# A change to a kernel

A Trainium2 kernel in raw Bass. Each change is traced through the code before it is run; then its result is given, and at the end why.

## The inputs

From the reference program:

~~~python
D_MODEL = 1024
BATCH = 1
SEQ = 1024
DEPTH = 1
POOL_WINDOWS = (2, 4, 8, 16)
POOL_GROUP = D_MODEL // 8
POOL_WIDTH = POOL_GROUP * len(POOL_WINDOWS)
N_HEADS = 8
HEAD_DIM = 64
ATTN_WIDTH = N_HEADS * HEAD_DIM
KV_LATENT = 128
IDX_HEADS = 8
IDX_DIM = 64
TOPK_MAX = 256
Q_BLOCK = 128
D_FF = 4 * D_MODEL
NUM_BUCKETS = 32
MAX_DISTANCE = 128
MAX_EXACT = NUM_BUCKETS // 2
ALPHA = (2 * DEPTH) ** 0.25
BETA = (8 * DEPTH) ** -0.25
LN_EPS = 1e-5
MIX_WIDTH = POOL_WIDTH + ATTN_WIDTH
SPLIT_SIZES = (POOL_WIDTH, ATTN_WIDTH, KV_LATENT, IDX_HEADS * IDX_DIM, IDX_DIM, IDX_HEADS)
D_IN = sum(SPLIT_SIZES)
SPLIT_POINTS = tuple(int(v) for v in np.cumsum(SPLIT_SIZES)[:-1])
kernel_name = "hymba_pool_dsa_deepnorm_trunk"
_drawn_inputs = setup_inputs
def setup_inputs(seed: int = 0) -> dict:
    key = jax.random.key(seed)
    ks = jax.random.split(key, 20)
    def nrm(k, shape, scale):
        return jax.random.normal(k, shape, jnp.float32) * scale
    L = DEPTH
    return {
        "x": nrm(ks[0], (BATCH, SEQ, D_MODEL), 1.0),
        "emb_ln_g": 1.0 + nrm(ks[1], (D_MODEL,), 0.02),
        "emb_ln_b": nrm(ks[2], (D_MODEL,), 0.02),
        "rel_bias": nrm(ks[3], (NUM_BUCKETS, N_HEADS), 0.5),
        "w_in": nrm(ks[4], (L, D_MODEL, D_IN), D_MODEL ** -0.5),
        "pool_w": nrm(ks[5], (L, len(POOL_WINDOWS), POOL_GROUP, POOL_GROUP), POOL_GROUP ** -0.5),
        "pool_scale": 1.0 + nrm(ks[6], (L, POOL_WIDTH), 0.02),
        "kv_norm_g": 1.0 + nrm(ks[7], (L, KV_LATENT), 0.02),
        "w_uk": nrm(ks[8], (L, KV_LATENT, N_HEADS, HEAD_DIM), KV_LATENT ** -0.5),
        "w_uv": nrm(ks[9], (L, KV_LATENT, N_HEADS, HEAD_DIM), KV_LATENT ** -0.5 * BETA),
        "w_o": nrm(ks[10], (L, MIX_WIDTH, D_MODEL), MIX_WIDTH ** -0.5 * BETA),
        "ln1_g": 1.0 + nrm(ks[11], (L, D_MODEL), 0.02),
        "ln1_b": nrm(ks[12], (L, D_MODEL), 0.02),
        "w_up": nrm(ks[13], (L, D_MODEL, D_FF), D_MODEL ** -0.5),
        "w_down": nrm(ks[14], (L, D_FF, D_MODEL), D_FF ** -0.5 * BETA),
        "ln2_g": 1.0 + nrm(ks[15], (L, D_MODEL), 0.02),
        "ln2_b": nrm(ks[16], (L, D_MODEL), 0.02),
    }
def setup_inputs(seed=0):
    import zlib
    import numpy as np
    out = dict(_drawn_inputs(seed))
    spreads = {}
    factors = {'emb_ln_b': 2.691,
     'rel_bias': 6.246,
     'pool_scale': 8.0,
     'kv_norm_g': 8.0,
     'ln1_g': 2.713,
     'ln1_b': 2.799,
     'ln2_g': 2.853,
     'ln2_b': 2.857}
    for name, (base, spread) in spreads.items():
        noise = np.random.default_rng([zlib.crc32(name.encode()), seed]).standard_normal(out[name].shape)
        drawn = base * np.exp(spread * noise) if base else spread * noise
        out[name] = __import__('jax').numpy.asarray(drawn.astype(out[name].dtype))
    for name, factor in factors.items():
        out[name] = (out[name] * factor).astype(out[name].dtype)
    return out
~~~

## The kernel

This version passes the check below. Parts that the changes do not touch are left out, as marked.

~~~python
from contextlib import ExitStack
import numpy as np
import concourse.bass as bass
from concourse import mybir
F32 = mybir.dt.float32
F32R = mybir.dt.float32r
ALU = mybir.AluOpType
ACT = mybir.ActivationFunctionType
P = 128
S = 1024
D = 1024
KT = D // P
# ... lines 13 to 46 left out
def chunk_uses(c):
    uses = [("ik", c), ("c", c)] + (["wuk", "bias"] if c == 0 else []) + [("iq", c, 0), ("iw", c), ("cR", c)] + [("iq", c, p) for p in (1, 2, 3)] + [("cT", c)]
    return uses + tokens_queries(c)
def tokens_queries(c):
    order = ("u0 u1 u2 po0 u3 po1 q0 po2 q1 po3 q2 q3", "q0 q1 q2 u0 vv0 u1 vv1 u2 vv2 po0 u3 po1 q3 po2 po3")[c]
    return [(name[:-1], 0 if name[:2] == "vv" else c, int(name[-1])) for name in order.split()]
def psum_uses():
    def attention(c):
        out = []
        for step in range(32 * c, 32 * c + 32 + 5):
            out += attention_step(c, step)
        return out[:-1]
    names = ["vecs"] + [("xT", 0, k) for k in range(KT)] + chunk_uses(0)
    names += [("near", n) for n in range(4)] + [("ql", 0, h) for h in range(HEADS)]
    names += [("xT", 1, k) for k in range(KT)] + chunk_uses(1)
    for c in range(2):
        names += [("ql", 1, h) for h in range(HEADS)] if c else []
        names += [("vv", 1, k) for k in range(2, NB)] if c else []
        names += attention(c) + [("proj", c, nh, b) for nh in range(2) for b in range(CB)]
        names += [("x1T", c, half, kp) for half in range(2) for kp in range(KT // 2)]
        names += [("mlp", c, n) for n in range(GROUPS * GT)]
    return names
def block_head(m):
    c, r = divmod(m, 32)
    pair, r = divmod(r, 2 * HEADS)
    return CB * c + 2 * pair + r % 2, r // 2
def attention_step(c, step):
    lo, hi = 32 * c, 32 * c + 32
    out = []
    if step % 2 == 1 and lo <= step - 3 < hi:
        out += [("pv", (step - 3) // 2)]
    if step == 0:
        out += [("vv", 0, 3)]
    if step < hi:
        out += [("tr", step, t) for t in range((block_head(step)[0] + 4) // 4)]
    if step % 4 == 2 and lo <= step - 6 < hi:
        out += [("rT", (step - 6) // 4)]
    return out
LAST_STEP = 32 + 5
LAST_UNIT = ("q", 1, 3)
def layer(nc, x, emb_ln_g, emb_ln_b, rel_bias, w_in, pool_w, pool_scale, kv_norm_g, w_uk, w_uv, w_o,
          ln1_g, ln1_b, w_up, w_down, ln2_g, ln2_b, buckets, spill, bias_rows, out):
    uses = psum_uses()
    G = {name: k for k, name in enumerate(uses)}
    TR = {name: n + 1 for n, name in enumerate(name for name in uses if name[0] == "tr")}
    VALUES = {name: n + 1 for n, name in enumerate(name for name in uses if name[0] == "vv")}
    EV = {name: sum(1 for n in uses[:k + 1] if n[0] not in ("proj", "rT", "pv")) for name, k in G.items()}
    xd = x.rearrange("o (b p) d -> (o b) p d", p=P)
    outd = out.rearrange("o (b p) d -> (o b) p d", p=P)
    spilld = spill.rearrange("(b p) d -> b p d", p=P)
    wind = w_in.rearrange("o (k p) n -> p (o k) n", p=P)
    wod = w_o.rearrange("o (k p) n -> p (o k) n", p=P)
    wupd = w_up.rearrange("o (k p) n -> p (o k) n", p=P)
    wdownd = w_down.rearrange("o (f p) n -> p (o f) n", p=P)
    with ExitStack() as ctx:
        def sb(name, shape, dt=F32):
            return ctx.enter_context(nc.sbuf_tensor(name, shape, dt))
        def sem(name):
            return ctx.enter_context(nc.semaphore(name))
        g_bank = [ctx.enter_context(nc.psum_tensor(f"g_bank{i}", [P, 512], F32)) for i in range(4)]
        wide = [ctx.enter_context(nc.psum_tensor(f"wide{i}", [P, 1024], F32)) for i in range(2)]
        def bank(name):
            if name in (("rT", 7), ("rT", 15)):
                return wide[1][:, 768:1024]
            if name[0] == "x1T" and name[2:] == (0, 3):
                return wide[1][:, 512:1024]
            if name[0] == "x1T" and name[2] == 1 and name[3] < 2:
                return wide[name[3]][:, 0:512]
            return g_bank[G[name] % 4]
        arena_at = -(-nc.sbuf_base // 32) * 32
        sb("arena", [P, (arena_at - nc.sbuf_base + int(116.25 * KB)) // 4])
        def part(name, kb, shape, dt=F32):
            return nc.alloc_sbuf_tensor_at(name, shape, dt, offset=arena_at + int(kb * KB))
        xhi = part("xhi", 0, [P, KT, CHUNK], F32R)
        xlo = part("xlo", 16, [P, KT, CHUNK], F32R)
        probs_hi = [part("probs_hi0", 0, [P, NB, 2, P], F32R), part("probs_hi1", 88.25, [P, NB, 2, P], F32R)]
        probs_lo = [part("probs_lo0", 8, [P, NB, 2, P], F32R), part("probs_lo1", 96.25, [P, NB, 2, P], F32R)]
        logit = part("logit", 16, [P, 2, S])
        mask = part("mask", 24, [P, 2, S])
        qlatT = part("qlatT", 32, [P, HEADS, CHUNK])
        qlat_hi = part("qlat_hi", 32, [P, HEADS, CHUNK], F32R)
        qlat_lo = part("qlat_lo", 48, [P, HEADS, CHUNK], F32R)
        relu_sb = part("relu_sb", 40, [P, 2, S])
        near_up = part("near_up", 32, [P, HEADS, NEAR])
        wuk_raw = part("wuk_raw", 32, [P, HEADS * HD])
        hots = part("hots", 34, [NBUCKET, FWIN])
        bias_row = part("bias_row", 35.5, [HEADS, FWIN])
        vec_rows = part("vec_rows", 37, [21, P])
        hhi = part("hhi", 32, [P, GT, CHUNK], F32R)
        hlo = part("hlo", 48, [P, GT, CHUNK], F32R)
        iq2 = part("iq2", 48, [P, HEADS, CHUNK], F32R)
        att_hi = part("att_hi", 0, [P, 4, CHUNK], F32R)
        att_lo = part("att_lo", 8, [P, 4, CHUNK], F32R)
        pool_hi = part("pool_hi", 16, [P, 4, CHUNK], F32R)
        pool_lo_part = part("pool_lo", 24, [P, 4, CHUNK], F32R)
        att_outT = part("att_outT", 64, [P, 4, CHUNK])
        uT = part("uT", 64, [P, 2, HIST + CHUNK])
        win = part("win", 68.125, [P, 2, HIST + CHUNK])
        pooledT = part("pooledT", 72.25, [P, 2, CHUNK])
        other0 = part("other0", 82.25, [P, 2, 2 * P])
        rec_wide0 = part("rec_wide0", 86.25, [P, 2, 2 * P])
        wuv_raw = part("wuv_raw", 38, [P, HEADS * HD])
        gains = part("gains", 104.25, [P, 2, D])
        latT = part("latT", 112.25, [P, S])
        v_part = [part(f"v_part{n}", kb, [P, D], F32R) for n, kb in enumerate((72, 76, 104.25, 108.25, 112.25))]
        relu_h = part("relu_h", 64, [P, 2, CHUNK])
        h_val = part("h_val", 68, [P, 2, CHUNK])
        y_stage = part("y_stage", 72, [P, CB, 512])
        park_at = ((32, 36, 64, 68, 72, 76, 88.25, 92.25), (32, 36, 40, 44, 48, 52, 56, 60))
        wo_hi = [[part(f"wo_hi{c}{u}", park_at[c][2 * u], [P, D], F32R) for u in range(4)] for c in range(2)]
        wo_lo = [[part(f"wo_lo{c}{u}", park_at[c][2 * u + 1], [P, D], F32R) for u in range(4)] for c in range(2)]
        end_hi = [part(f"end_hi{u}", 4 * u, [P, D], F32R) for u in range(4)]
        end_lo = [part(f"end_lo{u}", 16 + 4 * u, [P, D], F32R) for u in range(4)]
        craw = part("craw", 76.25, [P, CB, LAT])
        squares = part("squares", 78.25, [P, CB, LAT])
        lat_val = part("lat_val", 78.25, [P, CB, LAT])
        val = part("val", 80.25, [P, 2, CHUNK])
        latT_hi = part("latT_hi", 80.25, [P, S], F32R)
        work = part("work", 84.25, [P, S])
        latT_lo = part("latT_lo", 84.25, [P, S], F32R)
        pool_out0 = part("pool_out0", 88.25, [P, 4, CHUNK])
        key_hi = part("key_hi", 96.25, [P, S], F32R)
        key_lo = part("key_lo", 100.25, [P, S], F32R)
        emb_rows_g = part("emb_rows_g", 88.25, [P, 2, D])
        emb_stage = part("emb_stage", 96.25, [P, 2, D])
        rows = sb("rows", [P, CB, D])
        wring = [sb(f"wring{s}", [P, D]) for s in range(4)]
# ... lines 174 to 282 left out
        rec_full = sem("rec_full")
# ... lines 284 to 289 left out
        relu_ready = sem("relu_ready")
        score_added = sem("score_added")
# ... lines 292 to 361 left out
        def _(sp):
# ... lines 363 to 378 left out
            def load_mlp(c):
# ... lines 380 to 382 left out
                for g in range(GROUPS):
                    for j in range(GUNITS):
# ... lines 385 to 392 left out
                        if (g, j) == (0, 8):
                            sp.wait_ge(proj_full, 2 * CB)
                            sp.wait_ge(relu_ready, 48)
# ... lines 396 to 558 left out
        def mlp_lo(eng, c, g, last, before=None):
# ... lines 560 to 572 left out
        def _(pool):
# ... lines 574 to 678 left out
            def lo(*names):
# ... lines 680 to 685 left out
            lo(*units[U[("u", 0, 0)]:U[("q", 0, 2)]])
            inverse_std(EMB1, [0])
            lo(("q", 0, 2))
            inverse_std(EMB1, [1])
            lo(("q", 0, 3))
            inverse_std(EMB1, [2, 3])
            diagonals((2, 3))
            lo(("ik", 1), ("c", 1))
            x_lo(pool, "xT", 1, x_lo_pool)
            lo(("iq", 1, 0), ("iq", 1, 1))
            def ahead(p):
# ... lines 697 to 699 left out
                lo(unit)
# ... lines 701 to 703 left out
            for n, name in enumerate(units[U[("iq", 1, 3)] + 3:U[("wo", 0, 0, 2)]]):
                lo(name)
# ... lines 706 to 708 left out
            lo(*units[U[("wo", 0, 0, 2)]:U[("mlp", 0, 0)]])
            lo(("mlp", 0, 0), ("mlp", 0, 1))
# ... lines 711 to 724 left out
            lo(("wo", 1, 0, 0))
            head_masks(1)
            lo(("wo", 1, 0, 1), ("wo", 1, 0, 2), ("wo", 1, 0, 3))
# ... lines 728 to 735 left out
        def _(dve):
# ... lines 737 to 768 left out
            def add_score(n):
# ... lines 770 to 774 left out
                dve.wait_ge(relu_ready, n + 1)
# ... lines 776 to 832 left out
            def mask_logits(m):
# ... lines 834 to 837 left out
                if m >= 2:
                    i2 = block_head(m - 2)[0]
                    dve.wait_ge(g_full, EV[("tr", m - 2, (i2 + 4) // 4 - 1)])
                nc.vector.tensor_tensor_reduce(logit[:, m % 2, 0:length], wide[m % 2][:, 0:length],
                                               mask[:, m % 2, 0:length], -1.0, -TAKEN, ALU.add, ALU.min,
                                               neg_max[:, m % 2:m % 2 + 1]).then_inc(masked, 1)
            def probabilities_lo(m):
                i = block_head(m)[0]
                for t in range((i + 4) // 4):
                    name = ("tr", m, t)
                    n = min(4, i + 1 - 4 * t)
                    at = slice(4 * t, 4 * t + n)
                    dve.wait_ge(g_evac, EV[name])
                    nc.vector.tensor_tensor(pair_slot(probs_lo, m // 2)[:, at, m % 2, :],
                                            bank(name)[:, 0:n * P].rearrange("p (k q) -> p k q", k=n),
                                            pair_slot(probs_hi, m // 2)[:, at, m % 2, :].bitcast(F32),
                                            ALU.subtract).then_inc(probs_lo_ready, 1)
            def latents_lo(c):
                at = slice(0, CHUNK * (c + 1))
                dve.wait_ge(latT_hi_ready, c + 1)
                nc.vector.tensor_tensor(latT_lo[:, at], latT[:, at], latT_hi[:, at].bitcast(F32), ALU.subtract)\
                    .then_inc(latT_lo_ready, 1)
            def latent_query_lo(h):
                name = ("ql", 1, h)
                dve.wait_ge(g_evac, EV[name])
                nc.vector.scalar_tensor_tensor(out=qlat_lo[:, h, :], in0=bank(name)[:, :], scalar=HD ** -0.5,
                                               in1=qlat_hi[:, h, :].bitcast(F32), op0=ALU.mult, op1=ALU.subtract)\
                    .then_inc(qlat_lo_ready, 1)
            def values_lo(c, k):
                name = ("vv", c, k)
                dve.wait_ge(g_evac, EV[name])
                v = v_pairs(c, k)
                nc.vector.tensor_tensor(v[:, :, 1:3, :], bank(name)[:, :].rearrange("p (a e d) -> p a e d", a=4, e=2),
                                        v[:, :, 0:4:3, :].bitcast(F32), ALU.subtract).then_inc(v_lo_ready, 1)
            def fold(v):
                name = ("pv", v)
                main, other = halves(v)
                dve.wait_ge(pv_full, v + 1)
                if v >= 16:
                    nc.vector.tensor_copy(other_half(v)[main, :], bank(name)[other, 0:2 * P]).then_inc(pv_other, 1)
                dve.wait_ge(pv_other, v + 1)
                nc.vector.tensor_tensor(att_outT[main, v // 2 % 4, pair_tokens(v)], bank(name)[main, 0:2 * P], other_half(v)[main, :],
                                        ALU.add).then_inc(folded, 1)
            def reciprocals(w):
                dve.wait_ge(exp_ready, 4 * w + 4)
                nc.vector.reciprocal(exp_rec[:, w % 2, :], exp_sum[:, w % 2, :]).then_inc(rec_ready, 1)
            def scale_heads(w):
                dve.wait_ge(rec_full, w + 1)
                dve.wait_ge(folded, 2 * w + 2)
                a = att_outT[:, w % 4, pair_tokens(2 * w)]
                nc.vector.tensor_tensor(a, a, bank(("rT", w))[:, 0:2 * P], ALU.mult).then_inc(heads_normed, 1)
            def attention(c):
                for step in range(32 * c, 32 * c + 32 + 5):
                    if step < 32 * c + 32:
                        mask_logits(step)
                    if step == 1:
                        values_lo(0, 3)
                    if c and step == 32:
                        for k in range(2, NB):
                            values_lo(1, k)
                    if 32 * c + 2 <= step < 32 * c + 34:
# ... lines 899 to 905 stand in the diff
                        reciprocals((step - 5) // 4)
                    if step % 4 == 3 and 32 * c <= step - 7 < 32 * c + 32:
                        scale_heads((step - 7) // 4)
                    if step in (32 * c + 32, 32 * c + 33):
                        first = 1 if c and step == 32 * c + 32 else 2 * (step % 2)
                        mix_lo(c, 0, range(first, 2 * (step % 2) + 2))
            def mix_lo(c, n, pieces=range(4)):
                raw, hi_part, lo_part = ((pool_out[c], pool_hi, pool_lo_part), (att_outT, att_hi, att_lo))[n]
                for k in pieces:
                    dve.wait_ge(mix_hi_ready, 8 * c + 4 * n + k + 1)
                    nc.vector.tensor_tensor(lo_part[:, k, :], raw[:, k, :], hi_part[:, k, :].bitcast(F32), ALU.subtract)\
                        .then_inc(mix_lo_ready, 1)
            def x1_norm(c, l, b):
                n = 4 * l + b
                y = rows_of(c)[:, b, :]
                dve.wait_ge(gains_in, 32 * (2 + c))
                dve.wait_ge(stats_ready, n + 1)
                chain(nc.vector.scalar_tensor_tensor(out=y, in0=y, scalar=mean_var[:, n, 0:1], in1=gains[:, 0, :],
                                                     op0=ALU.subtract, op1=ALU.mult))
                dve.wait_ge(rstd_ready, n + 1)
                nc.vector.scalar_tensor_tensor(out=y, in0=y, scalar=rstd[:, n:n + 1], in1=gains[:, 1, :],
                                               op0=ALU.mult, op1=ALU.add).then_inc(x1_rows, 1)
            def add_residual(c, l):
                dve.wait_ge(rows_in, 16 * CB * (c + 1))
                dve.wait_ge(emb_rows, 4 * CB + CB * c)
                for nh, u, b in projection_steps():
                    n = 8 * c + 4 * nh + b
                    if u == 3:
                        dve.wait_ge(proj_full, n + 1)
                        piece = rows_of(c)[:, b, nh * 512:nh * 512 + 512]
                        nc.vector.scalar_tensor_tensor(out=piece, in0=piece, scalar=ALPHA, in1=bank(("proj", c, nh, b))[:, :],
                                                       op0=ALU.mult, op1=ALU.add).then_inc(wo_added, 1)
                        border = nh == 1 and b == CB - 1
                        if border:
                            x1_lo(dve, c, 0, [2])
                        dve.wait_ge(wo_added, n + 1)
                        nc.vector.bn_stats(stats[:, b, 6 * nh:6 * nh + 6], piece).then_inc(bn_ready, 1)
                        if border:
                            x1_lo(dve, c, 0, [3])
                        if nh == 1:
                            dve.wait_ge(bn_ready, n + 1)
                            nc.vector.bn_aggr(mean_var[:, 4 * l + b, :], stats[:, b, :]).then_inc(stats_ready, 1)
                            x1_norm(c, l, b)
                            if b == CB - 2:
                                x1_lo(dve, c, 0, range(2))
                    if c and (nh, u, b) == (0, 2, CB - 1):
                        for piece in range(4):
                            split_lo(dve, ("wo", 1, 1, piece), lo_dve)
                    if c and (nh, u, b) in ((0, 3, CB - 1), (1, 0, 0)):
                        split_lo(dve, ("mlp", 1, nh), lo_dve)
                    for d in dots_after(c, nh, u, b):
                        add_score(d)
                x1_lo(dve, c, 1, range(4))
            def last_products():
                for b in range(CB):
                    dve.wait_ge(y_added, CB + 16 * GROUPS - 8)
                    dve.wait_ge(wide_full, 16 * GROUPS - 8 + b + 1)
                    add_last(0, b)
                    half_statistics(0, b)
                for b in range(CB):
                    dve.wait_ge(wide_full, 16 * GROUPS - 4 + b + 1)
# ... lines 967 to 976 left out
            def add_last(nh, b):
                piece = score[:, b, nh * 512:nh * 512 + 512]
                nc.vector.scalar_tensor_tensor(out=piece, in0=wide[b // 2][:, (b % 2) * 512:(b % 2) * 512 + 512],
# ... lines 980 to 1032 left out
        def _(act):
# ... lines 1034 to 1050 left out
            def hi(name):
# ... lines 1052 to 1064 left out
            hi_of = hi
            def hi_after(name):
                hi(units[U[name] + 2])
# ... lines 1068 to 1104 left out
                            nc.scalar.activation(squares[:, b, :], craw[:, b, :], ACT.Square,
                                                 accum_out=csum[:, CB * c + b:CB * c + b + 1]).then_inc(csum_ready, 1)
                    if p == 2:
                        act.wait_ge(crstd_ready, c + 1)
                        act.wait_ge(csum_ready, CB * c + CB)
                        for b in range(CB):
                            at_b = crstd[:, CB * c + b:CB * c + b + 1]
                            nc.scalar.activation(lat_val[:, b, :], craw[:, b, :], ACT.Copy, scale=at_b).then_inc(lat_ready, 1)
                copy_out(("cT", c), latT[:, c * CHUNK:(c + 1) * CHUNK], bank(("cT", c))[:, :], scale=kv_g)
            def relu_dots(n):
                i = dot_of(n)[0]
                act.wait_ge(dots_full, n + 1)
                if n >= 2:
                    act.wait_ge(score_added, n - 1)
                nc.scalar.activation(relu_sb[:, n % 2, 0:(i + 1) * P], wide[n % 2][:, 0:(i + 1) * P], ACT.Relu)\
                    .then_inc(relu_ready, 1)
            def products(c):
                unit = 0
                for name in tokens_queries(c):
                    n = name[2]
                    if name[0] == "vv":
                        values_hi(0, n)
                        continue
                    if name == ("u", 1, 0):
                        act.wait_ge(iq_lo_ready, 2 * CB)
                        nc.scalar.activation(latT_hi[:, 0:CHUNK], latT[:, 0:CHUNK], ACT.Copy).then_inc(latT_hi_ready, 1)
                    if name[0] == "po":
                        copy_out(name, pool_out[c][:, n, :], bank(name)[:, :], scale=pscale[:, n:n + 1])
                        continue
                    hi_after(name)
                    if name[0] == "q":
                        copy_out(name, qT[:, n, :], bank(name)[:, :])
                    else:
                        if n >= 2:
                            act.wait_ge(pooled_ready, 4 * c + n - 1)
                        copy_out(name, uT[:, n % 2, HIST:HIST + CHUNK], bank(name)[:, :])
                    if c == 0:
                        relu_dots(2 * unit)
                        relu_dots(2 * unit + 1)
                    unit += 1
            def latent_queries(c, heads=range(HEADS)):
                for h in heads:
                    copy_out(("ql", c, h), (qlat_hi if c else qlatT)[:, h, :], bank(("ql", c, h))[:, :], scale=HD ** -0.5)
            def values_hi(c, k):
                copy_out(("vv", c, k), v_pairs(c, k)[:, :, 0:4:3, :],
                         bank(("vv", c, k))[:, :].rearrange("p (a e d) -> p a e d", a=4, e=2))
            def copy_other(v):
                main, other = halves(v)
                act.wait_ge(pv_full, v + 1)
                if v >= 4:
                    act.wait_ge(folded, v - 3)
                nc.scalar.activation(other_half(v)[main, :], bank(("pv", v))[other, 0:2 * P], ACT.Copy).then_inc(pv_other, 1)
            def exps(m):
                i = block_head(m)[0]
                act.wait_ge(masked, m + 1)
                p = logit[:, m % 2, 0:(i + 1) * P]
                nc.scalar.activation(p, p, ACT.Exp, scale=-1.0, bias=neg_max[:, m % 2:m % 2 + 1],
                                     accum_out=exp_sum[:, m // 4 % 2, m % 4:m % 4 + 1]).then_inc(exp_ready, 1)
            def attention(c):
                lo, hi = 32 * c, 32 * c + 32
                exps(lo)
# ... lines 1166 to 1175 stand in the diff
                            act.wait_ge(g_full, EV[("po", 1, 3)])
                            values_hi(0, 3)
                        elif name[0] == "tr":
                            m, t = name[1], name[2]
                            i = block_head(m)[0]
                            n = min(4, i + 1 - 4 * t)
                            if m % 2 == 0 and m >= 4:
                                act.wait_ge(pv_full, m // 2 - 1)
                            copy_out(name, pair_slot(probs_hi, m // 2)[:, 4 * t:4 * t + n, m % 2, :],
                                     ps[:, 0:n * P].rearrange("p (k q) -> p k q", k=n))
                    if step in (hi - 2, hi - 1):
                        pool_mix_hi(c, step % 2)
                    if c and step == hi + 1:
                        hi_of(("wo", 1, 0, 1))
            def pool_mix_hi(c, e):
                act.wait_ge(g_evac, EV[("tr", 32 * c + 30 + e, c)])
                for k in range(2 * e, 2 * e + 2):
                    nc.scalar.activation(pool_hi[:, k, :], pool_out[c][:, k, :], ACT.Copy).then_inc(mix_hi_ready, 1)
            def heads_mix_hi(c):
                act.wait_ge(masked, 32 * c + 32)
                act.wait_ge(heads_normed, 8 * c + 8)
                for k in range(4):
                    nc.scalar.activation(att_hi[:, k, :], att_outT[:, k, :], ACT.Copy).then_inc(mix_hi_ready, 1)
            def x1_hi(c, half, pieces):
                for kp in pieces:
                    name = ("x1T", c, half, kp)
# ... lines 1202 to 1207 stand in the diff
                           (0, 3, 3): [("mlp", c, 0)], (1, 0, 0): [("mlp", c, 1)]}
                for nh, u, b in projection_steps():
# ... lines 1210 to 1216 stand in the diff
                base, evacs, first = G[("mlp", c, 0)], EV[("mlp", c, 0)] + GT * past, U[("mlp", c, 0)] + GUNITS * past
                for j in range(GUNITS):
                    nh, u = divmod(j - GT, 4)
                    if dotted:
                        for d in mlp_dots(j):
                            relu_dots(d)
                    if dotted and j == 4:
                        act.wait_ge(score_added, 48)
                    if j >= GT and u == 3 and not (c == 1 and last):
                        for b in range(CB):
                            n = 8 * (GROUPS * c + past) + 4 * nh + b
                            act.wait_ge(wide_full, g * 8 + (n + 1))
                            act.wait_ge(y_added, g * 8 + (n + 1))
                            nc.scalar.activation(y_stage[:, b, :], wide[b // 2][:, (b % 2) * 512:(b % 2) * 512 + 512],
                                                 ACT.Copy, scale=1.0 / ALPHA).then_inc(y_evac, 1)
                    if last and c == 1 and j >= GUNITS - 6:
                        if j < GUNITS - 2:
                            hi(("mlp", 1, GROUPS * GUNITS - GUNITS + j + 2))
                        continue
                    wait_unit_done(act, c, g, j, past)
                    if not (last and j >= GUNITS - 2):
                        act.wait_ge(ring_in[(first + j + 2) % 4], g * (16 * GUNITS // 4) + arrivals(first + j + 2))
                        nc.scalar.activation(whi[(R[("mlp", c, 0)] + j) % 2][:, :], wring[(first + j + 2) % 4][:, :], ACT.Copy)\
                            .then_inc(hi_ready, 1)
                    elif j == GUNITS - 2:
                        hi(("wo", 1, 0, 0))
                    if j < GT:
                        act.wait_ge(h_lo_ready[c], g * GT + (past * GT + j + 1))
                        nc.scalar.activation(relu_h[:, j % 2, :], g_bank[(base + j) % 4][:, :], ACT.Relu).then_inc(g_evac, 1)
                        act.wait_ge(g_evac, g * GT + (evacs + j))
                        nc.scalar.activation(hhi[:, j, :], relu_h[:, j % 2, :], ACT.Square)
                        nc.scalar.activation(h_val[:, j % 2, :], relu_h[:, j % 2, :], ACT.Square).then_inc(h_ready, 1)
            def mlp_groups(c):
                if c == 0:
                    mlp(0, 0, False, dotted=True)
                with act.Fori(0, GROUPS - 2 + c) as g:
                    mlp(c, g, False, 1 - c)
                mlp(c, GROUPS - 1, True)
            act.sem_inc(y_evac, CB)
            copy_out("vecs", vecs[:, :], bank("vecs")[:, 0:21])
            act.wait_ge(g_evac, EV["vecs"])
            hi(units[0])
            transposed(0, "xT", emb_g, emb_b, x_lo_dve, 0)
            hi(units[1])
            keys_queries(0)
            products(0)
            for n in range(4):
                copy_out(("near", n), near_bias[:, 2 * n:2 * n + 2, :],
                         bank(("near", n))[:, :].rearrange("p (h n) -> p h n", h=2))
            act.wait_ge(score_added, 16)
            latent_queries(0)
            transposed(1, "xT", emb_g, emb_b, x_lo_pool, 0)
            keys_queries(1)
            products(1)
            attention(0)
            output_projection(0)
            nc.scalar.activation(latT_hi[:, :], latT[:, :], ACT.Copy).then_inc(latT_hi_ready, 1)
            mlp_groups(0)
            latent_queries(1)
            act.wait_ge(y_added, CB + 8 * GROUPS)
            act.wait_ge(spilled, 16 * (NB + CB))
# ... lines 1278 to 1281 left out
        def _(pe):
# ... lines 1283 to 1380 left out
            def dot(n):
# ... lines 1382 to 1385 left out
                if n >= 2:
                    pe.wait_ge(relu_ready, n - 1)
                length = (i + 1) * P
                q = iq2[:, h, i % CB * P:i % CB * P + P]
                for k0 in range(0, length, 512):
                    k1 = max(min(length, k0 + 512), k0 + 256)
                    nc.tensor.matmul(wide[n % 2][:, k0:k1], q, key_hi[:, k0:k1], start=True, stop=False)
                    last = nc.tensor.matmul(wide[n % 2][:, k0:k1], q, key_lo[:, k0:k1], start=False, stop=True)
# ... lines 1394 to 1428 left out
            def logits(m):
# ... lines 1430 to 1434 left out
                    pe.wait_ge(masked, m - 1)
                at = slice(i % CB * P, i % CB * P + P)
                for k0 in range(0, length, 512):
                    k1 = min(length, k0 + 512)
                    if i < CB:
                        last = nc.tensor.matmul(wide[m % 2][:, k0:k1], qlatT[:, h, at], latT[:, k0:k1], start=True, stop=True)
                    else:
                        k1 = max(k1, k0 + 256)
                        last = three_passes(wide[m % 2][:, k0:k1], qlat_hi[:, h, at], qlat_lo[:, h, at],
                                            latT_hi[:, k0:k1], latT_lo[:, k0:k1], True, True)
                last.then_inc(logits_full, 1)
            def attention(c):
                lo, hi = 32 * c, 32 * c + 32
                if c == 0:
                    evacuated(("ql", c, 7))
                    pe.wait_ge(relu_ready, 16)
                else:
                    pe.wait_ge(relu_ready, 48)
                    pe.wait_ge(latT_lo_ready, 2)
                logits(lo)
                logits(lo + 1)
                for k in range(2, NB) if c else ():
                    values(1, k)
                for step in range(lo, lo + LAST_STEP):
                    if step + 2 < hi:
                        logits(step + 2)
                    if (c, step) == (0, hi - 1):
                        pe.wait_ge(masked, 31)
                        dot(16)
                    if step == hi + 1:
                        if c == 0:
                            pe.wait_ge(masked, 32)
                            dot(17)
                        pooled_projection(c, 0)
                    if (c, step) == (0, hi + 2):
                        pooled_projection(c, 1)
                    for name in attention_step(c, step):
                        if name[0] == "tr":
                            m, t = name[1], name[2]
                            i = block_head(m)[0]
                            pe.wait_ge(exp_ready, m + 1)
                            transposes(name, [logit[:, m % 2, k * P:(k + 1) * P] for k in range(4 * t, min(4 * t + 4, i + 1))])
                        elif name[0] == "pv":
                            v = name[1]
                            i, h = block_head(2 * v + 1)
                            pe.wait_ge(probs_lo_ready, TR[("tr", 2 * v + 1, (i + 4) // 4 - 1)])
                            pe.wait_ge(v_lo_ready, VALUES[("vv", c, (i, 5 if i < 6 else 7)[c])])
                            if v == 16 * c:
                                pe.wait_ge(cells_zero, 8 * c + 8)
                            free(name)
                            for k in range(i + 1):
                                v_both = v_pairs(c, k)[:, h // 2, 2 * (h % 2):2 * (h % 2) + 2, :].rearrange("p b d -> p (b d)")
                                for tiles in (probs_hi, probs_lo):
                                    last = nc.tensor.matmul(bank(name)[:, 0:2 * P], v_both,
                                                            pair_slot(tiles, v)[:, k, :, :].rearrange("p h q -> p (h q)"),
                                                            start=k == 0 and tiles is probs_hi,
                                                            stop=k == i and tiles is probs_lo)
                            last.then_inc(pv_full, 1)
                        elif name[0] == "vv":
                            values(0, name[2])
                        elif name[0] == "rT":
                            w = name[1]
                            pe.wait_ge(rec_spread, w + 1)
                            free(name)
                            for e in range(2):
                                last = nc.tensor.transpose(bank(name)[:, e * P:e * P + P], rec_rows(w)[:, e * P:e * P + P], ident[:, :])
                            last.then_inc(rec_full, 1)
            def pooled_projection(c, b):
                name = ("wo", c, 0, 0)
                h, l = k_pairs(hi_tile(name)), k_pairs(lo_tile(name))
                at = slice(b * P, b * P + P)
                pe.wait_ge(*LO[name])
                free(("proj", c, 0, b))
                for k in range(2):
                    pe.wait_ge(mix_lo_ready, 8 * c + k + 1)
                    three_passes(bank(("proj", c, 0, b))[:, :], pool_hi[:, k, at], pool_lo_part[:, k, at], h[:, k, :], l[:, k, :],
                                 k == 0, False)
            def output_projection(c):
                pe.wait_ge(masked, 32 * c + 32)
                for nh, u, b in projection_steps():
                    if (nh, u) == (0, 0) and b < 2 - c:
                        continue
                    name = ("wo", c, nh, u)
                    if b == 0:
                        pe.wait_ge(*LO[name])
                    h, l = k_pairs(hi_tile(name)), k_pairs(lo_tile(name))
                    m_hi, m_lo = (pool_hi, pool_lo_part) if u < 2 else (att_hi, att_lo)
                    acc = bank(("proj", c, nh, b))[:, :]
                    at = slice(b * P, b * P + P)
                    if u == 0:
                        free(("proj", c, nh, b))
                    for k in range(2):
                        f = 2 * (u % 2) + k
                        if nh == 0 and b == 0:
                            pe.wait_ge(mix_lo_ready, 8 * c + 2 * u + k + 1)
                        last = three_passes(acc, m_hi[:, f, at], m_lo[:, f, at], h[:, k, :], l[:, k, :],
                                            u == 0 and k == 0, u == 3 and k == 1)
                    if u == 3:
                        last.then_inc(proj_full, 1)
                    elif nh == 0 and b == CB - 1:
                        last.then_inc(wo_used, 1)
                    for d in dots_after(c, nh, u, b):
                        if d == 19:
                            pe.wait_ge(heads_normed, 8)
                        dot(d)
                    if (nh, u, b) == (1, 1, CB - 1):
                        if c == 0:
                            pe.wait_ge(relu_ready, 32)
                        x1_transposes(c, 0, range(4))
                first_units(c, 0)
                x1_transposes(c, 1, range(4))
            def first_units(c, half):
                for j in range(2):
                    name = ("mlp", c, j)
                    pe.wait_ge(*LO[name])
                    out = bank(name)[:, half * 2 * P:half * 2 * P + 2 * P]
                    h, l = k_columns(whi[R[name] % 2]), k_columns(wlo[R[name] % 2])
                    at = slice(half * 2 * P, half * 2 * P + 2 * P)
                    for k in range(KT):
                        if j == 0:
                            x1_ready(c, half, k // 2)
                        if half and c == 0 and k in (2, 5):
                            dot(32 + 2 * j + (k == 5))
                        last = three_passes(out, h[:, k, :], l[:, k, :], xhi[:, k, at], xlo[:, k, at], k == 0, k == KT - 1)
                    if half:
                        last.then_inc(g_full, 1)
            def down_products(c, g, nh, b, u, slot_hi, slot_lo):
                h, l = k_pairs(slot_hi), k_pairs(slot_lo)
                acc = wide[b // 2][:, (b % 2) * 512:(b % 2) * 512 + 512]
                at = slice(b * P, b * P + P)
                for k in range(2):
                    f = 2 * u + k
                    last = three_passes(acc, hhi[:, f, at], hlo[:, f, at], h[:, k, :], l[:, k, :], f == 0, f == GT - 1)
                return last
            def mlp(c, g, last_group, past=0, first=False):
                dotted = first and c == 0
                base, evacs = G[("mlp", c, 0)], EV[("mlp", c, 0)] + GT * past
                sem_lo, lo_base = LO[("mlp", c, 0)]
                lo_base, seen = lo_base + GUNITS * past, GROUPS * c + past
                split = R[("mlp", c, 0)]
                if first:
                    first_units(c, 1)
                for j in range(2 if first else 0, GUNITS - 4 if last_group else GUNITS):
                    pe.wait_ge(sem_lo, g * GUNITS + (lo_base + j))
                    slot = (split + j) % 2
                    if j < GT:
                        pe.wait_ge(g_evac, g * GT + (evacs + j - 4))
                        dots = mlp_dots(j) if dotted else ()
                        column_products(g_bank[(base + j) % 4][:, :], slot, None, dots).then_inc(g_full, 1)
                        continue
                    nh, u = divmod(j - GT, 4)
                    if dotted and j == GT:
                        pe.wait_ge(relu_ready, 48)
                    if nh == 0:
                        pe.wait_ge(h_lo_ready[c], g * GT + (GT * past + 2 * u + 2 + 2))
                    for b in range(CB):
                        if u == 0:
                            pe.wait_ge(y_evac, g * 8 + (8 * seen + 4 * nh + b + 1))
                        last = down_products(c, g, nh, b, u, whi[slot], wlo[slot])
                        if u == 3:
                            last.then_inc(wide_full, 1)
                    if u < 3:
                        last.then_inc(unit_used, 1)
                if last_group:
                    for b in range(CB):
                        pe.wait_ge(y_evac, g * 8 + (8 * GROUPS * c + 4 + b + 1))
                        for u in range(4):
# ... lines 1602 to 1653 left out
~~~

## The check

Each version is built for the chip and then run in the instruction-level simulator with its race detector on. The run must end, and the outputs must be finite and agree with the reference within bounds. A version can fail by a data race, a semaphore race, a deadlock, NaN or inf, wrong values, a read of memory that it has not written, or a refusal by the build. The simulator fills memory that was never written with NaN and refuses most reads of bytes that still belong to an earlier tile.

## Change 1, to the kernel above

~~~diff
--- before.py
+++ after.py
@@ -899,7 +899,7 @@
                         probabilities_lo(step - 2)
                     if c and step == 32 * c + 32:
                         mix_lo(c, 0, [0])
-                    late = 4 if c else 5
+                    late = 4 if c or step >= 30 else 5
                     if step % 2 == late % 2 and 32 * c <= step - late < 32 * c + 32:
                         fold((step - late) // 2)
                     if step % 4 == 1 and 32 * c <= step - 5 < 32 * c + 32:
@@ -1166,10 +1166,12 @@
                 for k in range(2, NB) if c else ():
                     values_hi(1, k)
                 for step in range(lo, lo + LAST_STEP):
-                    if c == 0 and step % 2 == 0 and lo <= step - 4 < hi:
+                    if c == 0 and step % 2 == 0 and 0 <= step - 4 < 26:
                         copy_other((step - 4) // 2)
                     if step + 1 < hi:
                         exps(step + 1)
+                    if c == 0 and step in (29, 31, 33):
+                        copy_other((step - 3) // 2)
                     for name in attention_step(c, step):
                         ps = bank(name)
                         if name[0] == "vv":
@@ -1202,6 +1204,8 @@
                     full(name)
                     nc.scalar.activation(x1_at(xhi, half, kp), x1_bank(name), ACT.Copy).then_inc(g_evac, 1)
             def output_projection(c):
+                for d in (16, 17) if c == 0 else ():
+                    relu_dots(d)
                 heads_mix_hi(c)
                 next_hi = {(0, 0, 3): [("wo", c, 0, 2)], (0, 1, 3): [("wo", c, 0, 3), ("wo", c, 1, 0)],
                            (0, 2, 1): [("wo", c, 1, 1)], (0, 2, 3): [("wo", c, 1, 2)], (0, 3, 1): [("wo", c, 1, 3)],
@@ -1210,7 +1214,8 @@
                     for name in next_hi.get((nh, u, b), []):
                         hi(name)
                     for d in dots_after(c, nh, u, b):
-                        relu_dots(d)
+                        if d >= 18:
+                            relu_dots(d)
                 x1_hi(c, 0, range(4))
                 x1_hi(c, 1, range(4))
             def mlp(c, g, last, past=0, dotted=False):
~~~

### Trace

1. The hunks.
 - DVE `late`: for c=0 it becomes 4 from step 30. Touches `fold`, `folded`, `pv_other`.
 - ACT `copy_other`: even steps are kept only while `0 <= step - 4 < 26`.
 - ACT: `copy_other((step - 3) // 2)` at steps 29, 31, 33, after `exps(step + 1)`.
 - ACT `output_projection(0)`: `relu_dots` 16 and 17 now run before `heads_mix_hi(0)`. Touches `wide[0]`, `wide[1]`, `relu_sb`, `relu_ready`.
 - ACT loop: only d >= 18 remains there.

2. Is any fold lost or doubled? With late=5, steps 5, 7, ..., 29 give v=0..12. With late=4, steps 30, 32, 34 give 13, 14, 15, and step 36 fails `< 32`. That is sixteen folds in order. For c=1 nothing changes.

3. Are the copies complete? Steps 4..28 give v=0..12, then 29, 31, 33 give 13, 14, 15. `pv_other` therefore still counts v+1. The slot wait `folded >= v - 3` asks for 10, 11, 12. Folds 0..12 are on DVE by step 29, so none of these waits needs a later fold.

4. Can steps 29 to 30 lock up? ACT `exps(30)` needs masked 31, which is the first work of DVE step 30. `copy_other(13)` needs pv_full 14. PE issues pv 13 at step 29 after `probs_lo_ready` for tr 27, which DVE produces at its step 29. DVE `fold(13)` at step 30 then needs pv_other 14 from ACT step 29. PE tr 29 reuses the bank of pv 12 (four uses back), folded at DVE step 29. No cycle.

5. Steps 31 to 34. The uses run pv13, tr29, tr30, rT6, pv14, tr31, pv15. pv14 takes the bank of pv13, folded at DVE step 30. `scale_heads(6)` at step 31 needs folded 14, which is already issued. `copy_other(14)` at ACT step 31 needs pv14, which needs probs_lo of tr 29 from DVE step 31. `fold(14)` at step 32 follows it.
 At PE step 33 `pooled_projection(0, 0)` precedes pv15. It needs mix_lo_ready 1 and 2, from DVE step 32 after `fold(14)`, and ACT's `pool_mix_hi(0, 0)` was issued at step 30. pv15 needs probs_lo of tr 31 (DVE step 33), then `copy_other(15)`, then `fold(15)` at step 34. The chain ends.

6. Can the early relu overwrite queries still in use? `relu_sb` occupies 40 to 48 KB, under `qlatT` heads 4 to 7. ACT has passed `exps(31)`, which waits for `masked` 32, so all logits matmuls of this chunk are complete. Closed for SBUF.

7. Do the early relus have their inputs and counts? PE issues `dot(16)` at step 31 and `dot(17)` at step 33, giving dots_full 17 and 18. They need score_added 15 and 16, and ACT waited for 16 before `latent_queries(0)`. The order of `relu_ready` increments is unchanged, so no wait starves.

8. Which PSUM banks does `relu_dots(17)` read? It takes `wide[1][:, 0:(i+1)*P]`. `dot_of` is left out. Sixteen dots are consumed with chunk 0 and 48 exist in all, so dot 17 should be a second-chunk block with i >= 4. The read then covers at least columns 0:640, including the bank of columns 512:1023.

9. Who else uses that bank then? `bank(("rT", 7))` is `wide[1][:, 768:1024]`, the same bank on all partitions. PE writes it at step 34, after `dot(17)` and pv15. DVE reads it in `scale_heads(7)` at step 35.
 Formerly ACT ran `heads_mix_hi(0)` first, whose `act.wait_ge(heads_normed, 8 * c + 8)` placed relu 17 after that read. Now ACT goes from `copy_other(15)` through empty steps 34 to 36 into relu 16 and 17, waiting only for `dots_full` and `score_added`.

10. Does another wait order them? On the DVE side `scale_heads(7)` waits for rec_full 8 and folded 16, neither of which follows relu 17. On the PE side rT7 waits for `rec_spread` 8 and `free(name)`. The body of `free` is left out, but it cannot demand relu_ready 18: in the passing version relu 17 waited for heads_normed 8, which needs rT7 itself, so that would have hung. `dots_full` 18 comes before rT7, so it does not put the ACT read after it.
 The ACT read is unordered against the other two accesses. The columns differ, but the Trainium skill's PSUM page says two engines on one bank and quadrant collide even at disjoint columns, reads against reads included. The kernel guards this bank elsewhere: PE waits for heads_normed 8 before `dot(19)`.

11. Weighing: the retimed folds and copies hold. The moved relu 17 lost the `heads_normed` wait and can meet the rT7 transpose or DVE's read of it in the second bank of `wide[1]`. No count is wrong and no bytes overlap, so a hang or wrong values are less likely. The forecast is a PSUM bank conflict; the doubt is whether the detector judges by ordering or by actual overlap in time.

Verdict before the run: it fails with a data race (chance of passing: 14 in 100).

### Result

The version failed with a data race.

~~~text
PsumBankConflict: PSUM bank conflict (core 0): Activation READ(wide1) and the earlier PE WRITE(wide1) both use PSUM bank 7, partitions 0-31, and nothing orders them: the earlier instruction is PE instruction #1074 and engine Activation is only synchronized with PE instructions through #1066.
Prior Instruction I-6341 :  PE Matmult out=[dt.float32@wide1_set+896:[[1024, 128], [1, 128]]] in=[dt.float32@ident_set:[[128, 128], [1, 128]], dt.float32@rec_wide0_78_set+384:[[512, 128], [1, 128]]] start_tensor_calc=True stop_tensor_calc=True is_transpose=True tile_size=(128, 128) tile_position=(0, 0)  update:S[rec_full]++1
Current Instruction I-3759 : ACT Activation wait:S[score_added]>=16 out=[dt.float32@relu_sb_60_set+1024:[[2048, 128], [1, 768]]] in=[dt.float32@wide1_set:[[1024, 128], [1, 768]], 0, 1, 0] func=ActivationFunctionType.Relu  update:S[relu_ready]++1
~~~

## Trying a fix

Steps 8 to 10 found it: the ACT read of `wide1` waiting for `score_added` 16 is relu 17, and the PE write at `wide1` column 896 is the second rT7 transpose. Only relu 17 needs `heads_normed` 8 restored; relu 16 reads `wide[0]` and stays early.

~~~diff
--- before.py
+++ after.py
@@ -1206,4 +1206,6 @@
             def output_projection(c):
                 for d in (16, 17) if c == 0 else ():
+                    if d == 17:
+                        act.wait_ge(heads_normed, 8)
                     relu_dots(d)
                 heads_mix_hi(c)
~~~

`heads_normed` 8 follows DVE's read of rT7, which follows both transposes through `rec_full` 8, so relu 17 meets neither. The wait adds no cycle: `dot(17)`, rT7 and `scale_heads(7)` need nothing from relu 17, and `heads_mix_hi(0)` takes the same wait next. No count changes. The remaining risk is a later fault around the early relu 16 or `fold(15)`, resting on left-out lines; the traced waits make it small. Chance of passing: 90 in 100.

The patched version passed the check.

The run confirms that `heads_normed` 8 before relu 17 is enough for the check; the patched version was not run on a chip. The patch cures the conflict and leaves the folds, the copies and relu 16 as the change placed them. It gives up the overlap of relu 17 with rT 7, while relu 17 still precedes the `att_hi` copies. The code shows another place, which was not run: PE could wait for `relu_ready` 18 before rT 7, in place of the added ACT wait. With both waits, rT 7 and relu 17 would wait for each other.

## Why change 1 failed

The deciding rule is in the Trainium skill's PSUM page: two engines on one bank and quadrant collide even at disjoint columns, with error status and wrong or dropped data. Before the change, `act.wait_ge(heads_normed, 8 * c + 8)` at the head of `heads_mix_hi` protected these lines. A chip would be harmed whenever the accesses overlap in time; whether they do was not tried on a chip.

The trace in hindsight. The forecast was right. Steps 8 to 10 decided it: the width of relu 17, the bank of rT 7, and the lost `heads_normed` wait. Steps 2 to 5 hold as well, and the patched version passed with the retimed folds and copies in place. Step 8 rested on the left-out `dot_of` and gave at least 640 columns; the message shows 768. Step 10 inferred what the left-out `free` cannot wait for, soundly, from the passing order. The result settles the doubt left in step 11: the detector reports missing order on a bank. The message does not name DVE's read; the same move left it unordered too, and the restored wait covers both.

To carry over. When a PSUM access is moved ahead of a wait, list what that wait ordered, and check every other engine's use of each 2 KiB bank and quadrant that the access touches, disjoint columns included.
